# A change to a kernel

A Trainium2 kernel in raw Bass. Each change is traced through the code before it is run; then its result is given, and at the end why.

## The inputs

From the reference program:

~~~python
D_MODEL = 1024
BATCH = 1
SEQ = 512
DEPTH = 1
CHUNK = 64
N_META = 16
Q_BLOCK = 128
EPS = 1e-6
ROPE_THETA = 10000.0
CONV_W = 256
CONV_K = 3
MLA_HEADS = 8
QK_NOPE = 64
QK_ROPE = 32
QK_HEAD = QK_NOPE + QK_ROPE
V_HEAD = 64
MLA_W = MLA_HEADS * V_HEAD
Q_RANK = 256
KV_RANK = 128
RET_HEADS = 4
RET_HEAD = 64
RET_W = RET_HEADS * RET_HEAD
D_MIX = CONV_W + MLA_W + RET_W
IN_SPLITS = (CONV_W, CONV_W, CONV_W, CONV_W, Q_RANK, KV_RANK, QK_ROPE, MLA_W, RET_W, RET_W, RET_W, RET_W)
D_IN = int(np.sum(IN_SPLITS))
IN_OFFSETS = tuple(int(o) for o in np.cumsum(IN_SPLITS)[:-1])
MIX_WIDTH = D_MODEL
ATTN_WIDTH = MIX_WIDTH // 2
CONV_WIDTH = MIX_WIDTH - ATTN_WIDTH
HEAD_DIM = 64
N_HEADS = ATTN_WIDTH // HEAD_DIM
DILATED_PATTERNS = ((128, 1), (512, 4), (2048, 16))
CONV_KERNEL = 31
N_EXPERTS = 16
CAPACITY_FACTOR = 2
D_FF_EXPERT = 2816
NEG_INF = -1e30
IN_COLS = 3 * ATTN_WIDTH + 2 * CONV_WIDTH
_drawn_inputs = setup_inputs
def setup_inputs(seed=0):
    out = dict(first_inputs(seed))
    for name, value in second_inputs(seed + 1).items():
        if name != "x":
            out[name + "_2"] = value
    return out
def setup_inputs(seed=0):
    import zlib
    import numpy as np
    out = dict(_drawn_inputs(seed))
    spreads = {}
    factors = {'conv_b': 5.803,
     'q_a_norm': 8.0,
     'kv_a_norm': 6.714,
     'q_norm': 8.0,
     'k_norm': 8.0,
     'ret_norm': 3.117,
     'norm1_g_2': 4.703,
     'q_norm_g_2': 8.0,
     'k_norm_g_2': 8.0,
     'conv_dw_b_2': 5.858,
     'conv_ln_g_2': 13.539,
     'conv_ln_b_2': 8.0,
     'norm2_g_2': 4.129}
    for name, (base, spread) in spreads.items():
        noise = np.random.default_rng([zlib.crc32(name.encode()), seed]).standard_normal(out[name].shape)
        drawn = base * np.exp(spread * noise) if base else spread * noise
        out[name] = __import__('jax').numpy.asarray(drawn.astype(out[name].dtype))
    for name, factor in factors.items():
        out[name] = (out[name] * factor).astype(out[name].dtype)
    return out
~~~

## The kernel

This version passes the check below. Parts that the changes do not touch are left out, as marked.

~~~python
from contextlib import ExitStack
import numpy as np
import concourse.bass as bass
from concourse import mybir
F32 = mybir.dt.float32
U32 = mybir.dt.uint32
ALU = mybir.AluOpType
ACT = mybir.ActivationFunctionType
AX = mybir.AxisListType
P = 128
D = 1024
KD = D // P
S = 512
NT = S // P
META = 16
LT = S + META
# ... lines 17 to 39 left out
RH2 = FJ * D
# ... lines 41 to 44 left out
XOFF = WS + 2 * WSLOT
PRE_AT = XOFF + NT * D
SMALL = PRE_AT + FF
TURNS = [2, 3, 1, 0]
PRM = {}
# ... lines 50 to 76 left out
        self.arena, self.at, self.end = arena, at, end
# ... lines 78 to 91 left out
def build(nc, x, meta, wd, w_uq, w_ukv, w_router, w1, w3, w2, prm, ident_d, tab_d, iota_d, mask_d, out):
    with ExitStack() as ctx:
        A = ctx.enter_context(nc.sbuf_tensor("arena", [P, TOTAL], F32))
        PS = ctx.enter_context(nc.psum_tensor("PS", [P, 8, 512], F32))
        PF = PS[:, :, :].rearrange("p b c -> p (b c)")
        def sem(name):
            return ctx.enter_context(nc.semaphore(name))
        X = A[:, XOFF:XOFF + NT * D].rearrange("p (t d) -> p t d", t=NT)
        sm = Carve(A, SMALL, TOTAL)
        ident = sm(P)
        prm_s = sm(NPRM)
        wr = sm(KD * E).rearrange("p (k e) -> p k e", k=KD)
        iota = sm(S + NT)
        iota_row, iota_tok = iota[:, 0:S], iota[:, S:S + NT]
        ones = sm(1)
        eps = sm(1)
        stat = sm(9)
        rstd = sm(9)
        newt = sm(16)
        var = sm(16)
        ms = [sm(16), sm(16)]
        rs = [sm(16), sm(16)]
        nmax = sm(4)
        lsum = sm(32)
        krs = sm(5)
        linv = sm(32)
        TB = sm.at
        tab = sm(NTAB)
        def prm_c(name, i=0, n=1):
            a, _ = PRM[name]
            return prm_s[:, a + i:a + i + n]
        def tab_c(name):
            a, n = TAB[name]
            return tab[:, a:a + n]
        mcc, mss, rcc, rss = (tab_c(n).rearrange("p (t c) -> p t c", t=5) for n in ("mcc", "mss", "rcc", "rss"))
        bcc, bss = (tab_c(n).rearrange("p (t c) -> p t c", t=4) for n in ("bcc", "bss"))
        dec = tab_c("dec").rearrange("p (h c) -> p h c", h=RH)
        cm = tab_c("cm")
        ret_ones = tab_c("rones")
        c1 = Carve(A, 0, WS)
        UT = c1(KD * LT).rearrange("p (k c) -> p k c", k=KD)
# ... lines 133 to 139 stand in the diff
        CKVT = c1(LT)
        MZ = c1(NT * 512)
        RQT = c1(2 * S).rearrange("p (j c) -> p j c", j=2)
        RKT = c1(2 * LT).rearrange("p (j c) -> p j c", j=2)
        RV = c1(5 * 256)
        UP0 = c1.at
        SRZ = c1(1024)
        XM = SRZ
        CU1 = c1(2 * (S + 2)).rearrange("p (b c) -> p b c", b=2)
        CG = c1(1028)[:, 0:1024].rearrange("p (b c) -> p b c", b=2)
        UPW = A[:, UP0:UP0 + 2 * 768 + 1024]
        CGF = CG.rearrange("p b c -> p (b c)")
        KR, KRQ, KRT = (CGF[:, 512 + 160 * i:672 + 160 * i].rearrange("p (t c) -> p t c", t=5) for i in range(3))
        QK0 = c1.at
        QTOK = [c1(768), c1(768)]
        KTOK = [c1(768), c1(768)]
        V1 = c1(5 * 512)
        QT = c1(MH * S).rearrange("p (h c) -> p h c", h=MH)
        KT = c1(MH * LT).rearrange("p (h c) -> p h c", h=MH)
        rq_a, rq_b = (c1(4 * 32).rearrange("p (t c) -> p t c", t=4) for _ in range(2))
        rk_a, rk_b = (c1(5 * 32).rearrange("p (t c) -> p t c", t=5) for _ in range(2))
        RT1, RT2 = c1(512), c1(512)
        SCR = c1(1024)
        SD = [A[:, QK0:QK0 + 1792], BUFA[:, 0:1792], A[:, c1.at - 2048:c1.at - 256], A[:, BUFA_AT + 1792:BUFA_AT + 3584]]
        SCZ = A[:, QK0 + 1792:QK0 + 2816]
        RSQ = [BUFA[:, 0:512], BUFA[:, 512:1024]]
        RVAR = [BUFA[:, 1024:1536], BUFA[:, 1536:2048]]
        RFAC = [A[:, QK0:QK0 + 512], A[:, QK0 + 512:QK0 + 1024]]
        RTMP = A[:, QK0 + 1024:QK0 + 1536]
        PB = [BUFA[:, LT * i:LT * (i + 1)] for i in range(4)] + [A[:, QK0 + LT * i:QK0 + LT * (i + 1)] for i in range(2)]
        PT = [a.rearrange("p (f c) -> p f c", f=2) for a in (A[:, QK0 + 2 * LT:QK0 + 2 * LT + 1024], SCR)]
        PM0 = QK0 + 2 * LT + 1024
        PM = [A[:, PM0 + P * i:PM0 + P * (i + 1)] for i in range(2)]
        PTM = A[:, PM0 + 256:PM0 + 384]
        VM = A[:, PM0 + 384:PM0 + 896]
        KRG = c1(160).rearrange("p (t c) -> p t c", t=5)
# ... lines 176 to 178 left out
        U2 = [U2f[:, 0:D], U2f[:, D:2 * D]]
# ... lines 180 to 186 left out
        QT2, KT2 = (c2(4 * S).rearrange("p (j c) -> p j c", j=4) for _ in range(2))
        SM = [A[:, 512 * i:512 * (i + 1)] for i in range(6)]
        PT2 = c2(1024).rearrange("p (f c) -> p f c", f=2)
        tq_a, tq_b, tk_a, tk_b = (c2(4 * 64).rearrange("p (t c) -> p t c", t=4) for _ in range(4))
# ... lines 191 to 194 left out
        RG += [c2(RW) for _ in range(2)]
# ... lines 196 to 200 left out
        H2N = A[:, WS + WSLOT:WS + WSLOT + NT * D].rearrange("p (t d) -> p t d", t=NT)
# ... lines 202 to 210 left out
        JUNK = A[:, cb_g:cb_g + D]
        YE = cb(512)
        XT = cb(512)
        H2TF = cb(D)
# ... lines 215 to 217 left out
        CNT = cb(4 * NT).rearrange("p (t c) -> p t c", t=NT)
        RANK = cb(NT)
        AFF, AEX = (cb(NT * E).rearrange("p (t e) -> p t e", t=NT) for _ in range(2))
        AUXE = cb(2 * NT).rearrange("p (t c) -> p t c", t=NT)
        IDG = cb(2)
        NMX, ESUM, EINV = cb(NT), cb(NT), cb(NT)
        WSL = [A[:, WS + i * WSLOT:WS + (i + 1) * WSLOT] for i in range(2)]
        names = """cst_in tab_in gp_ready ustat u_ready ut_psum ut_ready lat_psum sq_ready lat_ready stat_psum lat_exp
# ... lines 226 to 235 left out
        x_in = [sem(f"x_in{i}") for i in range(5)]
        ws_in = [sem(f"ws_in{i}") for i in range(2)]
# ... lines 238 to 241 left out
            return n - sum(n > m for m in PRE) if first else n - len(PRE)
        ws_level, level = [], [0, 0]
        for g, (_, parts) in enumerate(GROUPS):
            level[g % 2] += 16 * len(parts)
            ws_level.append(level[g % 2])
        released = {0: ("lat_psum", 4), 1: ("mz_psum", 4), 2: ("e_psum", 5), 3: ("e_psum", 12), 4: ("f_psum", 4),
                    5: ("f_psum", 8), 6: ("op_psum", 7), 7: ("op_psum", 8), 8: ("f2_psum", 4), 9: ("f2_psum", 8),
                    10: ("z_psum", 4), 11: ("z_psum", 8), 12: ("z_psum", 12)}
        def group(g):
            n = sum(c for _, c in GROUPS[g][1])
            return WSL[g % 2][:, 0:KD * n].rearrange("p (k c) -> p k c", k=KD)
        def score_banks(i):
            t = TURNS[i // MH]
            return [2 * (i % 2), 2 * (i % 2) + 1] if t == NT - 1 else [i % 2] if t == 0 else [i % 4]
        def score_free(i):
            return max([j + 1 for j in range(i) if set(score_banks(j)) & set(score_banks(i))], default=0)
        def out_bank(q):
            return q - 2 if q in (2, 3) else 2 + q % 2
        def toks(t):
            return (t * P, P) if t < NT else (S, META)
        def ucol(t):
            return META + t * P if t < NT else 0
        UTX, UTM = UT[:, :, META:LT], UT[:, :, 0:META]
        block = ctx.enter_context(nc.Block())
        @block.sync
        def _(sp):
            def load_group(g):
                if g >= 2:
                    name, v = released[g - 2]
                    sp.wait_ge(s[name], v)
                at = 0
                for c, n in GROUPS[g][1]:
                    sp.dma_start(group(g)[:, :, at:at + n],
                                 wd[GROUPS[g][0]].rearrange("(k p) c -> p k c", p=P)[:, :, c:c + n]).then_inc(ws_in[g % 2], 16)
                    at += n
            sp.dma_start(X[:, 0, :], x[0:P, :]).then_inc(x_in[0], 16)
# ... lines 278 to 286 stand in the diff
            sp.dma_start(UPW[:, 0:1536].rearrange("p (k c) -> p k c", k=2), w_uq.rearrange("(k p) c -> p k c", p=P)).then_inc(s["tab_in"], 16)
            sp.dma_start(UPW[:, 1536:2560], w_ukv).then_inc(s["tab_in"], 16)
            sp.dma_start(wr, w_router.rearrange("(k p) e -> p k e", p=P)).then_inc(s["tab_in"], 16)
            sp.dma_start(iota, iota_d).then_inc(s["tab_in"], 16)
            sp.dma_start(QT[QH:QH + NT], mask_d[:, 0:S].unsqueeze(1).to_broadcast([NT, MH, S])).then_inc(s["tab_in"], 16)
            sp.dma_start(KT[QH:QH + NT], mask_d[:, S:S + LT].unsqueeze(1).to_broadcast([NT, MH, LT])).then_inc(s["tab_in"], 16)
            def spread(b):
                sp.wait_ge(s["gp_ready"], 3)
                sp.wait_ge(s["cu_done"], b + 1)
                for i in range(4):
                    for d in range(SH):
                        sp.dma_start(RG[4 * b + i][CG_W * d:CG_W * (d + 1), :],
                                     CU2[CG_W * i:CG_W * (i + 1), b, d:d + RW]).then_inc(rg_in[b], 16)
            for g in range(2, 11):
                load_group(g)
            spread(0), spread(1)
            load_group(11)
            spread(2), spread(3)
            for g in range(12, len(GROUPS)):
                load_group(g)
            sp.wait_ge(s["yt2_evac"], 4)
            sp.wait_ge(s["y2_done"], 4)
            w1v = w1.rearrange("e (k p) f -> e k p f", p=P)
            w3v = w3.rearrange("e (k p) f -> e k p f", p=P)
            w2v = w2.rearrange("e (h p j) d -> e h p (j d)", h=2, p=P)
            def chunk(e, n):
                if n < KD:
                    return w1v[e, n]
                if n < 2 * KD:
                    return w3v[e, n - KD]
                h, q = (n - 2 * KD) // 4, (n - 2 * KD) % 4
                return w2v[e, h][:, q * FF:(q + 1) * FF]
            def expert_loads(e, first):
                for n in range(CHUNKS):
                    i = place(n, first)
                    if first and n == PRE[0]:
                        continue
                    if first and i == SLOTS - 2:
                        sp.wait_ge(s["op2_psum"], 8)
                        sp.dma_start(PRE_IN[0], chunk(0, PRE[0])).then_inc(pre_in[0], 16)
                    if first and n == PRE[1]:
                        sp.dma_start(PRE_IN[1], chunk(0, n)).then_inc(pre_in[1], 16)
                        continue
                    if first and i >= SLOTS:
                        sp.wait_ge(s["ring_used"], n - SLOTS - (1 if n - SLOTS - len(PRE) < PRE[0] else 0))
                    if not first:
                        sp.wait_ge(s["ring_used"], e * CHUNKS + n - SLOTS + 1)
                    sp.dma_start(RING[i % SLOTS], chunk(e, n)).then_inc(ring_in[i % SLOTS], 16)
            expert_loads(0, True)
            with sp.Fori(1, E) as e:
                expert_loads(e, False)
            for n in range(2 * NT):
                sp.wait_ge(s["sc_add"], (E - 1) * 2 * NT + n + 1)
                t, d = n // 2, n % 2
                sp.dma_start(out[t * P:(t + 1) * P, d * 512:(d + 1) * 512], X[:, t, d * 512:(d + 1) * 512]).then_inc(s["out_done"], 16)
            sp.wait_ge(s["out_done"], 16 * 2 * NT)
        @block.gpsimd
        def _(gp):
# ... lines 345 to 347 left out
            gp.memset(stat, 1.0)
            gp.memset(rstd, 1.0)
# ... lines 350 to 354 left out
            gp.wait_ge(s["cst_in"], 32)
# ... lines 356 to 362 left out
            gp.tensor_scalar(REP[0:META, :].rearrange("p (h m) -> p h m", h=MH), ident[0:META, 0:META].unsqueeze(1).to_broadcast([META, MH, META]),
# ... lines 364 to 369 left out
            gp.tensor_tensor(tk_a, bcc, gain("k2", 64, 4), ALU.mult)
            gp.tensor_tensor(tk_b, bss, gain("k2s", 64, 4), ALU.mult)
            own.settle()
            own(gp.tensor_scalar(tq_a, tq_a, HD ** -0.5, None, ALU.mult))
            own(gp.tensor_scalar(tq_b, tq_b, HD ** -0.5, None, ALU.mult))
            own.settle()
            gp.memset(LN_ONES, 1.0 / S)
            gp.memset(CU2[:, :, 0:PAD], 0.0)
            gp.memset(CU2[:, :, PAD + S:CW], 0.0).then_inc(s["gp_ready"], 1)
            for b in range(4):
                if b == 2:
                    gp.wait_ge(s["ut_psum"], 5 + NT)
                w = prm_c("dw", b * NQ * SH, NQ * SH).unsqueeze(2).to_broadcast([P, NQ * SH, CG_W])
                pat = prm_c("pat", 0, CG_W).unsqueeze(1).to_broadcast([P, NQ * SH, CG_W])
                gp.tensor_tensor(DWD[b].rearrange("p (n c) -> p n c", c=CG_W), w, pat, ALU.mult).then_inc(s["dwd_ready"], 1)
            def add_blocks(src, ready):
                for j in range(1, 4):
                    gp.wait_ge(s[ready], j + 1)
                    i = gp.tensor_tensor(LA, src[:, 0, :] if j == 1 else LA, src[:, j, :], ALU.add)
                    if j < 3:
                        own(i)
                        own.settle()
                i.then_inc(s["ln_sum"], 1)
            add_blocks(CA, "cv_done")
            gp.wait_ge(s["mean_psum"], 1)
            add_blocks(LSQ, "lsq_done")
        @block.scalar
        def _(act):
            own = Own(act, s["act_own"])
            def rsqrt_seed(y, sums, inv_n):
                own(act.activation(y, sums, ACT.Ln, bias=eps[0:y.shape[0], :], scale=inv_n))
                own.settle()
                return act.activation(y, y, ACT.Exp, scale=-0.5)
            act.preload_act_table_set("natural_log_exp_and_others")
            act.wait_ge(s["gp_ready"], 1)
            for t in range(5):
# ... lines 406 to 414 stand in the diff
                act.wait_ge(s["lat_psum"], b + 1)
                src = PS[:, 4 + b, :] if b < 3 else PS[:, 7, 0:META]
                act.activation(SQ[:, b * 512:b * 512 + src.shape[1]], src, ACT.Square).then_inc(s["sq_ready"], 1)
            act.wait_ge(s["ut_ready"], 5)
            act.wait_ge(s["stat_psum"], 1)
            own(act.activation(rstd[:, 0:4], PS[:, 7, 32:36], ACT.Ln, bias=eps, scale=1.0 / 256))
            own(act.activation(rstd[:, 4:8], PS[:, 7, 36:40], ACT.Ln, bias=eps, scale=1.0 / 128))
            own(act.activation(rstd[0:META, 8:9], PS[0:META, 7, 40:41], ACT.Ln, bias=eps[0:META, :], scale=1.0 / 128))
            own.settle()
            act.activation(rstd, rstd, ACT.Exp, scale=-0.5).then_inc(s["lat_exp"], 1)
            for t in range(NT):
                act.wait_ge(s["mz_psum"], t + 1)
                if t >= 2:
                    act.wait_ge(s["mz_free"], t - 1)
                act.activation(SCR[:, (t % 2) * 512:(t % 2) * 512 + 512], PS[:, t % 2, :], ACT.Exp, scale=-1.0).then_inc(s["mz_exp"], 1)
            act.wait_ge(s["lat_rstd"], 1)
            def evac(t):
                _, n = toks(t)
                act.wait_ge(s["qk_psum"], t + 1)
                if t >= 2:
                    act.wait_ge(s["kT_psum"], t - 1)
                if t >= 1:
                    act.wait_ge(s["ms_ready"], t)
                if t < NT:
                    q = PS[:, 3:5, 0:384]
                    act.activation(QTOK[t % 2].rearrange("p (b c) -> p b c", b=2), q, ACT.Copy, scale=rstd[:, t:t + 1])
                    act.activation(QSQ[:, 0:768].rearrange("p (b c) -> p b c", b=2), q, ACT.Square, scale=rstd[:, t:t + 1])
                kv = PF[0:n, 5 * 512:7 * 512].rearrange("p (h c) -> p h c", h=MH)
                r = rstd[0:n, 4 + t:5 + t]
                act.activation(KTOK[t % 2][0:n, :].rearrange("p (h c) -> p h c", h=MH)[:, :, 0:NOPE], kv[:, :, 0:NOPE], ACT.Copy, scale=r)
                act.activation(QSQ[0:n, 768:1280].rearrange("p (h c) -> p h c", h=MH), kv[:, :, 0:NOPE], ACT.Square, scale=r)
                act.activation(V1[0:n, t * 512:(t + 1) * 512].rearrange("p (h c) -> p h c", h=MH), kv[:, :, NOPE:128], ACT.Copy,
                               scale=r).then_inc(s["qk_evac"], 1)
            def head_stats(t):
                _, n = toks(t)
                act.wait_ge(s["ms_ready"], t + 1)
# ... lines 451 to 470 left out
            for t in range(5):
                _, n = toks(t)
# ... lines 473 to 495 left out
            def ret_square(j):
                act.wait_ge(s["ro_psum"], j + 1)
                act.activation(RSQ[j], PS[:, 6 + j, :], ACT.Square).then_inc(s["ro_sq"], 1)
# ... lines 499 to 502 left out
            def probs(i):
                t = TURNS[i // MH]
                b = score_banks(i)[0]
                n = (t + 1) * P + META
# ... lines 507 to 509 left out
                act.activation(PB[i % 6][:, 0:n], PF[:, b * 512:b * 512 + n], ACT.Exp, bias=nmax[:, i % 4:i % 4 + 1],
                               accum_out=lsum[:, i:i + 1]).then_inc(s["p_done"], 1)
# ... lines 512 to 523 left out
            for k, t in enumerate(TURNS):
                act.wait_ge(s["xo_done"], 2 * k + 2)
                if k >= 2:
                    act.wait_ge(s["ut_psum"], 5 + k - 1)
                own(act.activation(U2[k % 2], X[:, t, :], ACT.Square, accum_out=stat[:, t:t + 1]))
                own.settle()
                rsqrt_seed(rstd[:, t:t + 1], stat[:, t:t + 1], 1.0 / D).then_inc(s["ustat"], 1)
# ... lines 531 to 544 left out
            for i in range(2 * NT):
# ... lines 546 to 548 left out
                act.activation(XSQ, PS[:, 4 + i % 4, :], ACT.Square).then_inc(s["z_sq"], 1)
# ... lines 550 to 555 left out
                if i == 4:
                    for j in range(4):
                        act.wait_ge(s["cen_done"], j + 1)
                        act.activation(LSQ[:, j, :], CA[:, j, :], ACT.Square).then_inc(s["lsq_done"], 1)
# ... lines 560 to 582 left out
            def probs2(i):
                act.wait_ge(s["nm2_ready"], i + 1)
                act.activation(SM[i % 6], SM[i % 6], ACT.Exp, scale=-1.0, bias=nmax[:, i % 4:i % 4 + 1],
                               accum_out=lsum[:, i:i + 1]).then_inc(s["p2_done"], 1)
# ... lines 587 to 605 left out
            def h2n_out(t):
                act.activation(H2N[:, t, :], X[:, t, :], ACT.Copy, scale=rstd[:, t:t + 1]).then_inc(s["h2n_ready"], 1)
            for t in range(NT):
# ... lines 609 to 612 left out
                own(act.activation(JUNK, X[:, t, :], ACT.Square, accum_out=stat[:, t:t + 1]))
                own.settle()
                rsqrt_seed(rstd[:, t:t + 1], stat[:, t:t + 1], 1.0 / D).then_inc(s["ustat"], 1)
                act.wait_ge(s["lg_sub"], t + 1)
                act.activation(AEX[:, t, :], PS[:, 7, t * E:(t + 1) * E], ACT.Exp, scale=rstd[:, t:t + 1], bias=NMX[:, t:t + 1],
                               accum_out=ESUM[:, t:t + 1]).then_inc(s["lg_exp"], 1)
# ... lines 619 to 627 left out
                act.activation(S1, PF[:, 0:FH], ACT.Silu).then_inc(s["s1_done"], 1)
                if not last_one:
                    gather_copy(e + 1)
                act.wait_ge(s["ht_psum"], e + 1)
                act.activation(HT[:, 0:4, :], PF[:, 0:4 * P].rearrange("p (j c) -> p j c", j=4), ACT.Copy).then_inc(s["ht_evA"], 1)
            gather_copy(0)
            expert(0, True, False)
            with act.Fori(1, E - 1) as e:
                expert(e, False, False)
            expert(E - 1, False, True)
        @block.vector
        def _(dve):
            own = Own(dve, s["dve_own"])
            def refine(y, sums, inv_n, have_v=None, signal=None):
                n, w = y.shape
                v, a = var[0:n, 0:w], newt[0:n, 0:w]
                if have_v is None:
                    own(dve.tensor_scalar(v, sums, inv_n, EPS, ALU.mult, ALU.add))
                own(dve.tensor_tensor(a, y, y, ALU.mult))
                own.settle()
                own(dve.scalar_tensor_tensor(a, a, -0.5, v, ALU.mult, ALU.mult))
                own.settle()
                i = dve.scalar_tensor_tensor(y, a, 1.5, y, ALU.add, ALU.mult)
                if signal:
                    i.then_inc(s[signal], 1)
                else:
                    own(i)
                    own.settle()
            def bc(ap, n):
                return ap.unsqueeze(2).to_broadcast([ap.shape[0], ap.shape[1], n])
            def rows(ap, h):
                return ap.unsqueeze(1).to_broadcast([ap.shape[0], h, ap.shape[1]])
            dve.wait_ge(s["gp_ready"], 1)
            dve.wait_ge(s["cst_in"], 32)
            for t in range(6):
                if t < 5:
# ... lines 664 to 671 stand in the diff
                    for f in range(2):
                        i = dve.tensor_tensor(UT[:, 4 * f:4 * f + 4, ucol(t - 1):ucol(t - 1) + n],
                                              PS[:, 2 * ((t - 1) % 2) + f, :].rearrange("p (k c) -> p k c", k=4)[:, :, 0:n],
                                              bc(prm_c("lnw", 4 * f, 4), n), ALU.mult)
                    i.then_inc(s["ut_ready"], 1)
            for b in range(4):
                dve.wait_ge(s["sq_ready"], b + 1)
                if b < 2:
                    i = dve.tensor_scalar(CQT[:, b * S:(b + 1) * S], PS[:, 4 + b, :], prm_c("qan", b), None, ALU.mult)
                elif b == 2:
                    i = dve.tensor_scalar(CKVT[:, 0:S], PS[:, 6, :], prm_c("kvan"), None, ALU.mult)
                else:
                    i = dve.tensor_scalar(CKVT[:, S:LT], PS[:, 7, 0:META], prm_c("kvan"), None, ALU.mult)
                i.then_inc(s["lat_ready"], 1)
            dve.wait_ge(s["kr_psum"], 1)
            dve.wait_ge(s["gp_ready"], 2)
            own(dve.tensor_copy(KR[:, 0:4, :], PS[:, 2, 0:128].rearrange("p (t c) -> p t c", t=4)))
            dve.tensor_copy(KR[0:META, 4, :], PS[0:META, 2, 128:160]).then_inc(s["kr_copied"], 1)
            dve.wait_ge(s["kr_copied"], 1)
            own(dve.tensor_tensor(KRQ, KR, KR, ALU.mult))
            own.settle()
            own(dve.tensor_reduce(krs, KRQ, AX.X, ALU.add))
            own.settle()
            own(dve.tensor_tensor(KRQ[:, :, 0:16], KR[:, :, 16:32], rk_b[:, :, 0:16], ALU.mult))
            own(dve.tensor_tensor(KRQ[:, :, 16:32], KR[:, :, 0:16], rk_b[:, :, 16:32], ALU.mult))
            own(dve.tensor_tensor(KRT, KR, rk_a, ALU.mult))
            own.settle()
            own(dve.tensor_tensor(KRG, KRQ, KRT, ALU.add))
            dve.wait_ge(s["lat_exp"], 1)
            own(dve.tensor_scalar(var[:, 0:4], PS[:, 7, 32:36], 1.0 / 256, EPS, ALU.mult, ALU.add))
            own(dve.tensor_scalar(var[:, 4:8], PS[:, 7, 36:40], 1.0 / 128, EPS, ALU.mult, ALU.add))
            own(dve.tensor_scalar(var[0:META, 8:9], PS[0:META, 7, 40:41], 1.0 / 128, EPS, ALU.mult, ALU.add))
            refine(rstd, None, None, have_v=True, signal="lat_rstd")
            def silu(e, z, dst):
                own(dve.tensor_scalar(e, e, 1.0, None, ALU.add))
                own.settle()
# ... lines 708 to 713 left out
            def reduce_heads(t):
                _, n = toks(t)
# ... lines 716 to 719 left out
                own(dve.tensor_reduce(m[0:n, 8:16], QSQ[0:n, 768:1280].rearrange("p (h c) -> p h c", h=MH), AX.X, ALU.add))
                if t < NT:
                    own(dve.tensor_reduce(m[:, 0:8], QSQ[:, 0:768].rearrange("p (h c) -> p h c", h=MH), AX.X, ALU.add))
                own.settle()
                dve.tensor_scalar(m[0:n, 8:16], m[0:n, 8:16], krs[0:n, t:t + 1], None, ALU.add).then_inc(s["ms_ready"], 1)
            def apply_heads(t):
                _, n = toks(t)
# ... lines 727 to 747 left out
            def kT_out(t):
                _, n = toks(t)
                kc = META + t * P if t < NT else 0
# ... lines 751 to 755 left out
            def rotate(t):
                _, n = toks(t)
# ... lines 758 to 765 left out
                src = PS[0:n, b, o:512].rearrange("p (h c) -> p h c", h=h)
                t1 = RT1[0:n, o:512].rearrange("p (h c) -> p h c", h=h)
                t2 = RT2[0:n, o:512].rearrange("p (h c) -> p h c", h=h)
                own(dve.tensor_tensor(t1, src, rows(rcc[0:n, t, :], h), ALU.mult))
                own(dve.tensor_tensor(t2[:, :, 0:32], src[:, :, 32:64], rows(rss[0:n, t, 0:32], h), ALU.mult))
                dve.tensor_tensor(t2[:, :, 32:64], src[:, :, 0:32], rows(rss[0:n, t, 32:64], h), ALU.mult).then_inc(s["e_free"], 1)
# ... lines 772 to 787 left out
            def ret_decay(i):
# ... lines 789 to 794 left out
                else:
                    ins = dve.tensor_tensor(SD[h][0:META, 1280:1792], PS[0:META, i % 2, :], dec[0:META, h, META:LT], ALU.mult)
# ... lines 797 to 858 left out
            def row_max(i):
                t, b = TURNS[i // MH], score_banks(i)[0]
                n = (t + 1) * P + META
# ... lines 862 to 864 left out
                dve.tensor_reduce(nmax[:, i % 4:i % 4 + 1], PF[:, b * 512:b * 512 + n], AX.X, ALU.max, negate=True).then_inc(s["nm_ready"], 1)
            def norm_p(n):
                c = (TURNS[n // 4] + 1) * P + META
# ... lines 868 to 871 left out
                for f in range(2):
                    h = (2 * n + f) % MH
                    p = PB[(2 * n + f) % 6]
                    dve.tensor_scalar(PM[n // 4 % 2][:, h * META:(h + 1) * META], p[:, 0:META], li[:, f:f + 1], None, ALU.mult)
                    i = dve.tensor_scalar(p[:, META:c], p[:, META:c], li[:, f:f + 1], None, ALU.mult)
# ... lines 877 to 905 left out
            def residual(q):
                t, n = TURNS[q // 2], q % 2
                dve.wait_ge(s["op_psum"], q + 1)
                xs = X[:, t, n * 512:(n + 1) * 512]
                dve.tensor_tensor(xs, xs, PS[:, out_bank(q), :], ALU.add).then_inc(s["xo_done"], 1)
            def norm_row(k):
                t = TURNS[k]
                dve.wait_ge(s["ustat"], 5 + k + 1)
                refine(rstd[:, t:t + 1], stat[:, t:t + 1], 1.0 / D)
                dve.tensor_scalar(U2[k % 2], X[:, t, :], rstd[:, t:t + 1], None, ALU.mult).then_inc(s["u_ready"], 1)
            def rowT_out(k):
                c = TURNS[k] * P
                dve.wait_ge(s["ut_psum"], 5 + k + 1)
# ... lines 919 to 922 left out
                i.then_inc(s["ut_ready"], 1)
# ... lines 924 to 951 left out
            for i in range(2 * NT):
# ... lines 953 to 957 left out
                dve.tensor_reduce(ms[i % 2][:, 0:8], XSQ.rearrange("p (h c) -> p h c", h=H2), AX.X, ALU.add).then_inc(s["z_ms"], 1)
# ... lines 959 to 994 left out
            def row_max2(i):
# ... lines 996 to 1001 left out
                dve.tensor_tensor_reduce(out=SM[i % 6], in0=PS[:, 2 * (i // 2 % 2) + i % 2, :], in1=cm[:, S - P - t * P:2 * S - P - t * P], scale=-1.0,
                                         scalar=3.0e38, op0=ALU.add, op1=ALU.min, accum_out=nmax[:, i % 4:i % 4 + 1]).then_inc(s["nm2_ready"], 1)
# ... lines 1004 to 1017 left out
            def residual2(i):
                t, n = i // 2, i % 2
                dve.wait_ge(s["op2_psum"], i + 1)
                xs = X[:, t, n * 512:(n + 1) * 512]
# ... lines 1022 to 1028 left out
            def row_rstd(t):
                dve.wait_ge(s["ustat"], 9 + t + 1)
                refine(rstd[:, t:t + 1], stat[:, t:t + 1], 1.0 / D)
            def logit_max(t):
                dve.wait_ge(s["lg_psum"], t + 1)
                own(dve.tensor_reduce(NMX[:, t:t + 1], PS[:, 7, t * E:(t + 1) * E], AX.X, ALU.max, negate=True))
                own.settle()
                dve.tensor_tensor(NMX[:, t:t + 1], NMX[:, t:t + 1], rstd[:, t:t + 1], ALU.mult).then_inc(s["lg_sub"], 1)
# ... lines 1037 to 1042 left out
            def count(t, c, bank, c0, c1, op, value, into):
                return dve.tensor_scalar(into[:, 0:c1 - c0], PS[:, bank, c0:c1], value[:, t, :], None, op, ALU.add, accum_out=CNT[:, t, c:c + 1])
            def count_equal(t, bank, value, into):
                return dve.scalar_tensor_tensor(into[:, 0:P], PS[:, bank, t * P:(t + 1) * P], value[:, t, :], TRI, ALU.is_equal, ALU.mult,
                                                accum_out=CNT[:, t, 2:3])
# ... lines 1048 to 1053 left out
            def count_last_tile(e, bank, value):
# ... lines 1055 to 1061 left out
                dve.tensor_reduce(RANK, CNT, AX.X, ALU.add).then_inc(s["rank_done"], 1)
# ... lines 1063 to 1096 left out
            def rank(e):
# ... lines 1098 to 1101 left out
                for t in range(NT - 1):
                    count_early(t, 7, AUXE[:, :, 1:2], [H2TF[:, 0:S], H2TF[:, S:D], G][t])
# ... lines 1104 to 1108 left out
                                  ALU.mult).then_inc(s["xe_ready"], 1)
            def slots_out(e):
                dve.wait_ge(s["idg_psum"], e + 1)
                dve.tensor_copy(IDG, PS[:, 7, 0:2]).then_inc(s["idg_ready"], 1)
            def expert(e, last_one):
                if not last_one:
                    rank(e + 1)
                dve.wait_ge(s["s1_done"], e + 1)
                dve.wait_ge(s["ring_used"], e * CHUNKS + 2 * KD)
                dve.tensor_tensor(HH, S1, PF[:, 3 * 512:3 * 512 + FH], ALU.mult).then_inc(s["hh_done"], 1)
                dve.wait_ge(s["idg_ready"], e + 1)
                dve.tensor_scalar(G, iota_row, IDG[:, 0:1], IDG[:, 1:2], ALU.is_equal, ALU.mult).then_inc(s["gates_ready"], 1)
                dve.wait_ge(s["ht_psum"], e + 1)
                dve.tensor_copy(HT[:, 4:FJ, :], PF[:, 4 * P:FH].rearrange("p (j c) -> p j c", c=P)).then_inc(s["ht_evD"], 1)
                if not last_one:
                    gather_out(e + 1)
                dve.wait_ge(s["ring_used"], (e + 1) * CHUNKS)
                dve.tensor_copy(YE, PS[:, 6, :]).then_inc(s["ye_ready"], 1)
                if not last_one:
                    dve.wait_ge(s["gates_ready"], e + 1)
                    slots_out(e + 1)
                for n in range(2 * NT):
                    t, d = n // 2, n % 2
                    dve.wait_ge(s["sc_psum"], e * (2 * NT) + n + 1)
                    xs = X[:, t, d * 512:(d + 1) * 512]
                    dve.tensor_tensor(xs, xs, PS[:, [3, 4, 5, 7][n % 4], :], ALU.add).then_inc(s["sc_add"], 1)
            gather_out(0)
            slots_out(0)
            with dve.Fori(0, E - 1) as e:
                expert(e, False)
            expert(E - 1, True)
        @block.tensor
        def _(pe):
            def project(dst, lhs, rhs, inc=None, v=None):
                for k in range(KD):
                    i = pe.matmul(dst, lhs(k), rhs(k), start=k == 0, stop=k == KD - 1)
# ... lines 1145 to 1164 stand in the diff
            for t in range(5):
                c, n = toks(t)
                i = project(PS[0:n, 2, 32 * t:32 * t + 32], lambda k: UT[:, k, ucol(t):ucol(t) + n], lambda k: w1g[:, k, 0:32])
            i.then_inc(s["kr_psum"], 1)
            pe.wait_ge(s["sq_ready"], 4)
            pe.wait_ge(s["lat_ready"], 4)
            pe.wait_ge(s["gp_ready"], 1)
            for t in range(NT):
                for b in range(2):
                    pe.matmul(PS[:, 7, 32 + t:33 + t], SQ[:, b * 512 + t * P:b * 512 + (t + 1) * P], ones, start=b == 0, stop=b == 1)
            for t in range(5):
                c, n = toks(t)
                i = pe.matmul(PS[0:n, 7, 36 + t:37 + t], SQ[:, 1024 + c:1024 + c + n], ones, start=True, stop=True)
            i.then_inc(s["stat_psum"], 1)
            for t in range(NT):
                if t >= 2:
                    pe.wait_ge(s["mz_free"], t - 1)
                project(PS[:, t % 2, :], lambda k: w1g[:, k, 32 + t * P:32 + (t + 1) * P], lambda k: UTX[:, k, :], "mz_psum")
            pe.wait_ge(s["tab_in"], 112)
            def up(t):
                c, n = toks(t)
                if t >= 1:
                    pe.wait_ge(s["qk_evac"], t)
                if t < NT:
                    for f in range(2):
                        for b in range(2):
                            pe.matmul(PS[:, 3 + f, 0:384], CQT[:, b * S + c:b * S + c + P], UPW[:, b * 768 + f * 384:b * 768 + (f + 1) * 384],
                                      start=b == 0, stop=b == 1)
                for f in range(2):
                    i = pe.matmul(PS[0:n, 5 + f, :], CKVT[:, c:c + n], UPW[:, 1536 + f * 512:1536 + (f + 1) * 512], start=True, stop=True)
                i.then_inc(s["qk_psum"], 1)
            def turn_q(t):
                pe.wait_ge(s["q_ready"], t + 1)
                pe.wait_ge(s["rrT_evac"], t) if t >= 1 else pe.wait_ge(s["mz_free"], 4)
                for h in range(MH):
                    i = pe.transpose(PS[0:QH, h // 4, (h % 4) * P:(h % 4 + 1) * P], QTOK[t % 2][:, h * QH:(h + 1) * QH], ident)
                i.then_inc(s["qT_psum"], 1)
            def turn_k(t):
# ... lines 1203 to 1205 left out
                for h in range(MH):
                    i = pe.transpose(PS[0:QH, h // 4, (h % 4) * P:(h % 4) * P + n], KTOK[t % 2][0:n, h * QH:(h + 1) * QH], ident[0:n, 0:n])
                i.then_inc(s["kT_psum"], 1)
            def ret_in(i):
# ... lines 1210 to 1212 left out
                if i in (0, 5):
                    pe.wait_ge(ws_in[g % 2], ws_level[g])
# ... lines 1215 to 1222 left out
                wg = group(g)
                b = [2, 7][i % 2]
                if i >= 10:
                    j = i - 10
                    project(PS[:, b, :], lambda k: wg[:, k, 256 + j * P:256 + (j + 1) * P], lambda k: UTX[:, k, :], "e_psum")
                elif i >= 5:
                    project(PS[0:n, b, 0:256], lambda k: UT[:, k, c:c + n], lambda k: wg[:, k, 0:256], "e_psum")
                elif t < NT:
                    project(PS[:, b, :], lambda k: UT[:, k, c:c + n], lambda k: wg[:, k, :], "e_psum")
                else:
                    project(PS[0:n, b, 256:512], lambda k: UT[:, k, c:c + n], lambda k: wg[:, k, 256:512], "e_psum")
            def turn_ret(t):
# ... lines 1235 to 1237 left out
                for j in range(0 if t < NT else 2, 4):
                    i = pe.transpose(PS[:, 0, j * P:j * P + n], RT1[0:n, j * P:(j + 1) * P], ident[0:n, 0:n])
# ... lines 1240 to 1255 left out
            def ret_out(j):
                pe.wait_ge(s["ret_s"], 10 * j + 10)
                pe.wait_ge(s["e_free"], 6 + j)
                for b in range(5):
                    for f in range(2):
# ... lines 1261 to 1264 left out
                        else:
                            i = pe.matmul(PS[64 * f:64 * f + 64, 6 + j, :], RV[0:META, 1024 + h * 64:1088 + h * 64], SD[h][0:META, 1280:1792],
# ... lines 1267 to 1272 left out
            def scores(i):
                t, h, b = TURNS[i // MH], i % MH, score_banks(i)[0]
                n = (t + 1) * P + META
# ... lines 1276 to 1283 left out
            def conv_project(n, k):
                wg = group(4 + n // 4)
                blk = (n % 2) * 256 + ((n % 4) // 2) * P
                if n >= 4:
                    for h in range(2):
                        i = pe.matmul(PS[:, 2 + 2 * (n % 2) + h, 0:LH], wg[:, k, blk:blk + P], UT[:, k, META - 2 + h * LH:META - 2 + (h + 1) * LH],
                                      start=k == 0, stop=k == KD - 1)
                else:
                    i = pe.matmul(PS[:, n + 2, :], wg[:, k, blk:blk + P], UTX[:, k, :], start=k == 0, stop=k == KD - 1)
# ... lines 1293 to 1299 left out
            for n in range(8):
                if n % 4 == 0:
                    pe.wait_ge(ws_in[(4 + n // 4) % 2], ws_level[4 + n // 4])
# ... lines 1303 to 1323 left out
            def turn_p(n):
# ... lines 1325 to 1328 left out
                for f in range(2):
                    p = PB[(2 * n + f) % 6]
                    for b in range(t + 1):
                        i = pe.transpose(PS[:, 4 + f, b * P:(b + 1) * P], p[:, META + b * P:META + (b + 1) * P], ident)
                if n % 4 == 3:
                    pe.wait_ge(s["yo_free"], k) if k >= 1 else pe.wait_ge(s["ptm_evac"], 1)
                    i = pe.transpose(PS[:, 6 + (k + 1) % 2, 0:P], PM[k % 2], ident)
# ... lines 1336 to 1357 left out
            pe.matmul(PS[:, 7, :], REP[0:META, :], V1[0:META, NT * 512:(NT + 1) * 512], start=True, stop=True)
            def out_project(q, k0, k1):
                t, n = TURNS[q // 2], q % 2
                if q < 2 and k0 == 0:
                    pe.wait_ge(ws_in[(6 + n) % 2], ws_level[6 + n])
# ... lines 1363 to 1366 left out
                wg = group(6 + n)
# ... lines 1368 to 1395 left out
            def turn_row(k):
                pe.wait_ge(s["u_ready"], 5 + k + 1)
                if k >= 2:
                    pe.wait_ge(s["ut_ready"], 5 + k - 1)
                for m in range(KD):
                    i = pe.transpose(PS[:, 4 + 2 * (k % 2) + m // 4, (m % 4) * P:(m % 4 + 1) * P], U2[k % 2][:, m * P:(m + 1) * P], ident)
                i.then_inc(s["ut_psum"], 1)
# ... lines 1403 to 1411 left out
            def conv_in2(j, f, c0, c1):
                g, blk = 8 + j // 2, f * 256 + (j % 2) * P
                if f == 0 and j % 2 == 0 and c1 == S:
                    pe.wait_ge(ws_in[g % 2], ws_level[g])
                wg = group(g)
                i = project(PS[:, (2 * j + f) % 4, c0:c1], lambda k: wg[:, k, blk:blk + P], lambda k: UT2[:, k, c0:c1])
                if c0 == 0:
                    i.then_inc(s["f2_psum"], 1)
            pe.wait_ge(s["ut_ready"], 5 + NT - 1)
# ... lines 1421 to 1424 left out
            pe.wait_ge(s["ut_ready"], 5 + NT)
# ... lines 1426 to 1431 left out
            def turn_z(i):
# ... lines 1433 to 1437 left out
                for j in range(4):
                    ins = pe.transpose(PS[:, i % 2, j * P:(j + 1) * P], XT1[:, j * P:(j + 1) * P], ident)
# ... lines 1440 to 1460 left out
            for i in range(3 * NT):
                g, t = 10 + i // NT, i % NT
                if t == 0:
                    pe.wait_ge(ws_in[g % 2], ws_level[g])
# ... lines 1465 to 1470 left out
                wg = group(g)
                project(PS[:, 4 + i % 4, :], lambda k: UT2[:, k, t * P:(t + 1) * P], lambda k: wg[:, k, :], "z_psum")
# ... lines 1473 to 1483 left out
            def turn_p2(n):
# ... lines 1485 to 1487 left out
                for f in range(2):
                    for b in range(NT):
                        ins = pe.transpose(PS[:, 4 + f, b * P:(b + 1) * P], SM[(2 * n + f) % 6][:, b * P:(b + 1) * P], ident)
# ... lines 1491 to 1503 left out
            def out_project2(i, k0, k1):
                t, n = i // 2, i % 2
                if t == 0 and k0 == 0:
                    pe.wait_ge(ws_in[(13 + n) % 2], ws_level[13 + n])
# ... lines 1508 to 1511 left out
                wg = group(13 + n)
# ... lines 1513 to 1532 left out
            def router_turn(t, f):
# ... lines 1534 to 1536 left out
                for k in range(4 * f, 4 * f + 4):
                    i = pe.transpose(PS[:, 4 + f, (k % 4) * P:(k % 4 + 1) * P], X[:, t, k * P:(k + 1) * P], ident)
# ... lines 1539 to 1545 left out
            def turn_own(t, bank):
                return pe.transpose(PS[:, bank, t * P:(t + 1) * P], AB[:, t, :], ident)
# ... lines 1548 to 1565 left out
            def keep_busy(n):
                for _ in range(n):
                    pe.matmul(PS[:, 3, 0:256], ident, X[:, 0, 0:256], start=True, stop=True)
# ... lines 1569 to 1590 left out
            def gather_turn(e):
                pe.wait_ge(s["xt_ready"], e + 1)
                for j in range(4):
                    i = pe.transpose(PS[:, 7, j * P:(j + 1) * P], XT[:, j * P:(j + 1) * P], ident)
# ... lines 1595 to 1609 left out
            def expert(e, first, last_one):
# ... lines 1611 to 1630 left out
                for j in range(FJ):
                    i = pe.transpose(PF[:, j * P:(j + 1) * P], HHJ[:, j, :], ident)
# ... lines 1633 to 1667 left out
def _tables():
# ... lines 1669 to 1675 left out
    pos1 = np.stack([META + t * P + p for t in range(NT)] + [p], 1)
# ... lines 1677 to 1697 left out
    mask[:, S + META:] = np.where((c // P == b) & (c % P >= 64), NEG, 0.0)
    return tab, iota, mask
def kernel(**inputs):
# ... lines 1701 to 1735 left out
    put("own", np.arange(P)[:, None] // META == np.arange(MH)[None, :])
    put("retc", np.concatenate([v["ret_norm"][0]] * 2)[:, None])
    tab, iota, mask = _tables()
    arrays = {
        "x": v["x"][0], "meta": v["meta_tokens"], "w_in": v["w_in"][0], "w_out": v["w_out"][0], "w_in_2": v["w_in_2"],
        "w_out_2": v["w_out_2"], "w_uq": v["w_uq"][0], "w_ukv": v["w_ukv"][0], "w_router": v["w_router_2"],
        "w1": v["w1_2"], "w3": v["w3_2"], "w2": v["w2_2"], "prm": prm, "ident": np.eye(P, dtype=f), "tab": tab, "iota": iota, "mask": mask,
# ... lines 1743 to 1746 left out
    out = nc.dram_tensor("out_x", (S, D), F32, kind="ExternalOutput").ap()
    build(nc, d["x"], d["meta"], {k: d[k] for k in ("w_in", "w_out", "w_in_2", "w_out_2")}, d["w_uq"], d["w_ukv"], d["w_router"],
          d["w1"], d["w3"], d["w2"], d["prm"], d["ident"], d["tab"], d["iota"], d["mask"], out)
    r = run_bass_kernel_spmd(nc, [arrays], core_ids=[0])
    return r.results[0]["out_x"].reshape(1, S, D)
~~~

## The check

Each version is built for the chip and then run in the instruction-level simulator with its race detector on. The run must end, and the outputs must be finite and agree with the reference within bounds. A version can fail by a data race, a semaphore race, a deadlock, NaN or inf, wrong values, a read of memory that it has not written, or a refusal by the build. The simulator fills memory that was never written with NaN and refuses most reads of bytes that still belong to an earlier tile. The race detector takes semaphore waits and drains, with what follows from them, as order. Queue order serves between TensorE's matmuls and transposes, except in the row-tile case below; on another engine it does not order a compute instruction's write after an earlier compute instruction's read, whatever the distance. It also counts as data races, when nothing orders them, two engines on one PSUM bank and 32-partition quadrant, reads included; two matmuls from different row tiles of one tiling mode into one bank and quadrant; and two Pool instructions in which different Q7 cores both read or both write the same 16 partitions, the cores being counted from each operand's start partition. A wait on an engine's compute instruction covers its earlier compute instructions. Most reads of SBUF or PSUM bytes last written under another tensor's name are refused, padding included.

## Change 1, to the kernel above

~~~diff
--- before.py
+++ after.py
@@ -133,7 +133,8 @@
         YT = A[:, 0:KD * S].rearrange("p (k c) -> p k c", k=KD)
         BUFA_AT = c1.at
         BUFA = c1(2400)
-        U = [BUFA[:, 0:D], BUFA[:, D:2 * D]]
+        DIAG = [BUFA[:, 0:P], BUFA[:, P:2 * P]]
+        XSQR = BUFA[:, 2 * P:2 * P + D]
         SQ = BUFA[:, 0:1552]
         QSQ = BUFA[:, 0:1280]
         CQT = c1(2 * S)
@@ -278,9 +279,10 @@
             sp.dma_start(ident, ident_d).then_inc(s["cst_in"], 16)
             sp.dma_start(prm_s, prm).then_inc(s["cst_in"], 16)
             for t in range(1, NT):
+                if t == NT - 1:
+                    load_group(0)
                 sp.dma_start(X[:, t, :], x[t * P:(t + 1) * P, :]).then_inc(x_in[t], 16)
             sp.dma_start(XM[0:META, :], meta).then_inc(x_in[4], 16)
-            load_group(0)
             sp.dma_start(tab, tab_d).then_inc(s["tab_in"], 16)
             load_group(1)
             sp.wait_ge(s["u_ready"], 5)
@@ -406,9 +408,7 @@
                 _, n = toks(t)
                 src = X[:, t, :] if t < NT else XM[0:META, :]
                 act.wait_ge(x_in[t], 16)
-                if t >= 2:
-                    act.wait_ge(s["ut_psum"], t - 1)
-                own(act.activation(U[t % 2][0:n, :], src, ACT.Square, accum_out=stat[0:n, t:t + 1]))
+                own(act.activation(XSQR[0:n, :], src, ACT.Square, accum_out=stat[0:n, t:t + 1]))
                 own.settle()
                 rsqrt_seed(rstd[0:n, t:t + 1], stat[0:n, t:t + 1], 1.0 / D).then_inc(s["ustat"], 1)
             for b in range(4):
@@ -664,8 +664,7 @@
                     _, n = toks(t)
                     dve.wait_ge(s["ustat"], t + 1)
                     refine(rstd[0:n, t:t + 1], stat[0:n, t:t + 1], 1.0 / D)
-                    src = X[:, t, :] if t < NT else XM[0:META, :]
-                    dve.tensor_scalar(U[t % 2][0:n, :], src, rstd[0:n, t:t + 1], None, ALU.mult).then_inc(s["u_ready"], 1)
+                    dve.tensor_scalar(DIAG[t % 2][0:n, 0:n], ident[0:n, 0:n], rstd[0:n, t:t + 1], None, ALU.mult).then_inc(s["u_ready"], 1)
                 if t >= 1:
                     c, n = toks(t - 1)
                     dve.wait_ge(s["ut_psum"], t)
@@ -1145,20 +1144,29 @@
                 if inc:
                     i.then_inc(s[inc], 1)
                 return i
-            pe.wait_ge(s["cst_in"], 32)
-            for t in range(5):
+            pe.wait_ge(x_in[0], 16)
+            for _ in range(7):
+                pe.matmul(PS[:, 7, 0:256], X[:, 0, 0:P], X[:, 0, 0:256], start=True, stop=True)
+            w = group(0)
+            def turn_in(t):
                 _, n = toks(t)
+                src = X[:, t, :] if t < NT else XM[0:META, :]
                 pe.wait_ge(s["u_ready"], t + 1)
                 if t >= 2:
                     pe.wait_ge(s["ut_ready"], t - 1)
                 for k in range(KD):
-                    i = pe.transpose(PS[:, 2 * (t % 2) + k // 4, (k % 4) * P:(k % 4) * P + n], U[t % 2][0:n, k * P:(k + 1) * P], ident[0:n, 0:n])
+                    i = pe.matmul(PS[:, 2 * (t % 2) + k // 4, (k % 4) * P:(k % 4) * P + n], src[:, k * P:(k + 1) * P], DIAG[t % 2][0:n, 0:n],
+                                  start=True, stop=True)
                 i.then_inc(s["ut_psum"], 1)
+            def latents(b, f):
+                project(PS[:, 4 + b, f * 256:(f + 1) * 256], lambda k: w[:, k, b * P:(b + 1) * P], lambda k: UTX[:, k, f * 256:(f + 1) * 256],
+                        "lat_psum" if f == 1 else None)
+            turn_in(0), turn_in(1), turn_in(2)
+            pe.wait_ge(ws_in[0], ws_level[0])
+            pe.wait_ge(s["ut_ready"], 2)
+            latents(0, 0), turn_in(3), turn_in(4), latents(1, 0), latents(2, 0)
             pe.wait_ge(s["ut_ready"], 5)
-            pe.wait_ge(ws_in[0], ws_level[0])
-            w = group(0)
-            for b in range(3):
-                project(PS[:, 4 + b, :], lambda k: w[:, k, b * P:(b + 1) * P], lambda k: UTX[:, k, :], "lat_psum")
+            latents(0, 1), latents(1, 1), latents(2, 1)
             project(PS[:, 7, 0:META], lambda k: w[:, k, 2 * P:3 * P], lambda k: UTM[:, k, :], "lat_psum")
             pe.wait_ge(ws_in[1], ws_level[1])
             w1g = group(1)
~~~

### Trace

Step 1. Hunks in order.
- Hunk 1: `U` (BUFA 0:2048) is dropped. `DIAG` takes BUFA 0:128 and 128:256, and `XSQR` takes BUFA 256:1280. `SQ` stays at BUFA 0:1552.
- Hunk 2 (sync): `load_group(0)` moves ahead of the load of X[:, 3, :]. `wait_ge(s["u_ready"], 5)` is kept.
- Hunk 3 (scalar): the squares go to `XSQR`, and the `ut_psum` wait at t >= 2 goes.
- Hunk 4 (vector): `DIAG[t % 2]` = ident * rstd replaces the normalised row, and still increments `u_ready`.
- Hunk 5 (tensor): the `cst_in` wait is replaced by `x_in[0]`, and seven warm matmuls go to bank 7. The transposes become matmuls of X or XM against DIAG into banks 0 to 3. The latent projections are split into two column halves in banks 4 to 6, some before `turn_in(3)`.

Step 2. Is XSQR safe without the removed wait? The scalar engine alone touches BUFA 256:1280 in this phase. Each square goes through `own(...)` and `own.settle()` before the next, so the write at t=1 follows the one at t=0. The old wait guarded the PE's read of U, which no longer exists. The following `SQ` writes wait for `lat_psum` and come later on the same engine, behind settled squares. Nothing is open here.

Step 3. Can DIAG be overwritten while the PE reads it? The vector loop at t=0 writes DIAG[0] (`u_ready` 1). At t=1 it writes DIAG[1], then waits `ut_psum` 1, which is the end of turn_in(0). At t=2 it rewrites DIAG[0], after that wait. At t=3 DIAG[1] follows `ut_psum` 2, and at t=4 DIAG[0] follows `ut_psum` 3. The depth of two holds.
SQ's block b=0 covers both DIAG slots, and `act.wait_ge(s["lat_psum"], b + 1)` needs latents(0, 1), issued after turn_in(4). Matmuls complete in program order according to the Trainium skill's TensorE page, so all DIAG reads are finished by then.

Step 4. Who brings ident and X to their new readers? The vector engine waits `cst_in` 32 before reading ident. PE reads of X[:, t, :] wait `u_ready` t+1, which follows `ustat` t+1, which follows the scalar engine's `x_in[t]` wait. The warm matmuls read X[:, 0, :] after `x_in[0]` 16. Later PE uses of ident inherit `cst_in` through `u_ready`, so dropping the PE's own wait costs nothing.

Step 5. Operand shapes. At t=0 the stationary operand is X[:, 0, k*128:(k+1)*128], [128,128], and the moving one is DIAG [128,128]. The output [128,128] sits in a quarter of a bank. The result is X transposed times the diagonal, with column j scaled by rstd[j], as wanted. At t=4 K is 16, with XM[0:16, 128 columns] and DIAG[0:16, 0:16] giving [128,16]. All start at partition 0 and are fp32. The operands are legal and the values right.

Step 6. PSUM banks and accumulate bits. turn_in uses banks 0,1 for even t and 2,3 for odd t. turn_in(2) waits `ut_ready` 1, turn_in(3) waits 2 and turn_in(4) waits 3, so each pair is drained first. Do the half projections spoil each other? latents(0,0) finishes its eight matmuls in bank 4 columns 0:256 before latents(0,1) starts with `start=True` in 256:512. The Trainium skill's PSUM page says `first_mm` clears bits but not data, so the closed half survives. Latent bank 5's second half is written while the scalar engine reads bank 4, which are different banks. The warm output in bank 7 is overwritten over 0:META by a group that starts afresh, and no other engine reads that bank before `lat_psum` 4.

Step 7. Do the early projections read finished UT? Half f=0 covers tokens 0 to 255, which are evacuations 0 and 1, and `pe.wait_ge(s["ut_ready"], 2)` precedes it. Half f=1 and the meta projection follow `ut_ready` 5. The `lat_psum` increments happen only for f=1, giving 1, 2, 3 and then 4 for meta, which match the waits.

Step 8. A cycle? PE needs `ws_in[0]` before turn_in(3). Sync issues group 0 without a wait, since `g >= 2` is false, ahead of X[:, 3, :]. The vector engine at t=4 waits `ut_psum` 4, met by turn_in(3), which needs `u_ready` 4 and `ut_ready` 2, both already produced. Sync's `u_ready` 5 depends on the t=4 DIAG, which needs `ut_psum` 3 only. No cycle shows.

Step 9. Who now reads XM, and what reuses its bytes? `UP0 = c1.at`, `SRZ = c1(1024)`, `XM = SRZ`, so XM is A columns UP0 to UP0+1024, rows 0:16. `UPW = A[:, UP0:UP0 + 2 * 768 + 1024]` starts at the same column. Sync does:
`sp.wait_ge(s["u_ready"], 5)`
and the very next line is `sp.dma_start(UPW[:, 0:1536]...)`, which writes all 128 partitions and covers every XM byte.
Before the change, `u_ready` 5 came from the vector instruction that read XM, so that wait closed the reads. Now the fifth increment comes from the write of DIAG[0][0:16, 0:16], which reads only ident and rstd. The reader of XM is turn_in(4): `src[:, k * P:(k + 1) * P]` for k = 0..7.

Step 10. Does anything else order that DMA after turn_in(4)? PE begins turn_in(4) by waiting for the same `u_ready` 5, so both sides are released by one event. turn_in(4) also waits `ut_ready` 3 and stands behind latents(0,0) and turn_in(3), so it may start later still. Its completion is `ut_psum` 5, which sync does not wait on here. The earlier sync items (tab, groups 0 and 1) carry no wait on PE. The scalar engine's XM read is ordered through `ustat` 5, but the PE's eight reads are not. The DMA's write and these reads overlap rows 0:16, columns UP0 to UP0+1024, with no path between them. Should the DMA land early, the meta columns of UT would also be built from w_uq.

Step 11. Remaining: uses of `U` inside omitted lines cannot be seen, and `U2` is a separate name. The growth in SBUF is nil, as the new views lie in BUFA.

Step 12. Weighing. The DIAG slots, the banks, the accumulate bits and the counts all close. The moved read of XM does not: the wait that protected it now fires before its reader starts. It is unordered on every schedule, and the detector judges ordering rather than timing, so a data race between the w_uq DMA and turn_in(4) is the expected first failure. Wrong values would be only its consequence.

Verdict before the run: it fails with a data race (chance of passing: 3 in 100).

### Result

The version failed with a data race.

~~~text
RaceCondition: Single-core race (core 0)
READ(arena) without proper synchronization with prior op WRITE(arena) that updates tab_in to 32, but this READ only waited on tab_in >= 0. The prior op is SDMA packets on HWDGE queue of SP (qSPDynamicHW) engines 0,1,2,3,4,5,6,7,8,9,10,11,12,13,14,15 (#10 on engine 0).
Prior Instruction I-63 :  SP DMACopy wait:S[u_ready]>=5 out=[dt.float32@arena_set+13584:[[56784, 128], [768, 2], [1, 768]]] in=[dt.float32@in_w_uq_set:[[768, 128], [98304, 2], [1, 768]]] queue=qSPDynamicHW mode=Copy oob_is_err=True cce_op=AluOpType.bypass single_packet=False ant_dge_precooked=True  update:S[tab_in]+=16
Current Instruction I-2581 :  PE Matmult wait:S[ut_ready]>=3 out=[dt.float32@PS_set:[[4096, 128], [1, 16]]] in=[dt.float32@arena_set+4224:[[56784, 16], [1, 16]], dt.float32@arena_set+13584:[[56784, 16], [1, 128]]] start_tensor_calc=True stop_tensor_calc=True tile_size=(32, 128) tile_position=(0, 0) 
~~~

## Trying a fix

Steps 9 and 10 found it: I-63, the w_uq copy raising tab_in to 32, waits u_ready>=5; I-2581 is turn_in(4)'s XM matmul, its operand at arena column 13584, where that copy starts. Sync must wait for ut_psum 5, the readers' completion.

~~~diff
--- before.py
+++ after.py
@@ -286,5 +286,5 @@
             sp.dma_start(tab, tab_d).then_inc(s["tab_in"], 16)
             load_group(1)
-            sp.wait_ge(s["u_ready"], 5)
+            sp.wait_ge(s["ut_psum"], 5)
             sp.dma_start(UPW[:, 0:1536].rearrange("p (k c) -> p k c", k=2), w_uq.rearrange("(k p) c -> p k c", p=P)).then_inc(s["tab_in"], 16)
             sp.dma_start(UPW[:, 1536:2560], w_ukv).then_inc(s["tab_in"], 16)
~~~

The last matmul of turn_in(4) raises ut_psum to 5, so the wait covers all eight XM reads and, through u_ready 5 and ustat 5, the scalar square. No cycle arises: turn_in(4) needs groups and rows that sync issues earlier. Later ut_psum increments stay on the same engine, in order. The remaining risk is a hidden fault in left-out lines or another reuse of BUFA; it looks small. Chance of passing: 90 in 100.

The patched version passed the check.

The run confirms that the new wait removes the race and that no other fault shows in the simulator; the patched version was not run on a chip. The patch cures the fault: the `w_uq` copy now follows the last read of `XM`. It gives up the overlap of that copy and the five after it that raise `tab_in` with `turn_in(4)`. Of these six copies only the `w_uq` one overwrites `XM`, so those for `wr` and `iota` could be moved in front of the wait as far as `XM` goes, with the `w_uq` copy kept behind it. That order was not run, and it rests on any waits for `tab_in` in the left-out lines.

## Why change 1 failed

The rule that decides comes from the check's wording: only waits, drains and what follows from them order two engines. Before the change the vector engine's read of `XM` raised the awaited semaphore itself, so the overwriting copy followed it. The result on a chip could be wrong: the Trainium skill's overview calls unsynchronised concurrent access to the same memory a real hazard, and `w_uq` values could enter the meta columns of `UT`.

The trace in hindsight. The verdict was right. Step 9 decided it by asking who now reads XM and what `u_ready` 5 still proves; step 10 found no other path. Both hold. Step 5 checked the K = 16 matmul's shapes but not its tile size, which the message prints as `tile_size=(32, 128)`. The patched version has the same matmuls and passed, so the simulator settles that doubt and those over DIAG, XSQR, the banks and the early latents; none of it settles the chip. Step 11 rests on left-out lines for `U`. The trace named no second fault, and the run showed none.

To carry over. When a read moves to another engine, list each wait that used the old reader's increment as proof the buffer was free, including waits on queues the change leaves alone, and check that the increment still follows the last read.
